# A change to a kernel

A Trainium2 kernel in Tile. Each change is traced through the code before it is run; then its result is given, and at the end why.

## The inputs

From the reference program:

~~~python
D_MODEL = 1024
BATCH = 1
SEQ = 512
DEPTH = 2
DEC_BATCH = 8
DEC_SEQ = 8
PAST_LEN = 256
PAGE_SIZE = 128
A_WIDTH = D_MODEL // 2
B_WIDTH = D_MODEL - A_WIDTH
HEAD_DIM = 64
FOX_HEADS = A_WIDTH // HEAD_DIM
Q_BLOCK = 128
FORGET_BIAS = 3.0
RG_BLOCKS = 8
RG_BD = B_WIDTH // RG_BLOCKS
RG_CONV = 4
RG_C = 8.0
POOL_WINDOWS = (2, 4, 8, 16)
POOL_GROUPS = len(POOL_WINDOWS)
POOL_GD = D_MODEL // POOL_GROUPS
POOL_BUF = max(POOL_WINDOWS) - 1
D_FF = 3 * D_MODEL
FFN_CONV = 3
N_AB_LAYERS = (DEPTH + 1) // 2
N_POOL_LAYERS = DEPTH // 2
IN_SPLITS = (A_WIDTH, 2 * A_WIDTH, 3 * A_WIDTH, 3 * A_WIDTH + FOX_HEADS, 3 * A_WIDTH + FOX_HEADS + B_WIDTH)
IN_WIDTH = 3 * A_WIDTH + FOX_HEADS + 2 * B_WIDTH
EPS = 1e-6
NEG = -1e30
kernel_name = "fox_rglru_pool_convffn_step"
~~~

The reference program's inputs, by name, type and shape:

~~~text
x_prompt: float32 [1, 512, 1024]
x_sample: float32 [8, 8, 1024]
cache_k: float32 [1, 20, 128, 8, 64]
cache_v: float32 [1, 20, 128, 8, 64]
cache_logf: float32 [1, 20, 128, 8]
state_rg_h: float32 [1, 8, 512]
state_rg_conv: float32 [1, 8, 3, 512]
state_pool: float32 [1, 8, 15, 1024]
state_ffn_conv: float32 [2, 8, 2, 6144]
page_table: int32 [8, 2]
norm_mix: float32 [2, 1024]
norm_ffn: float32 [2, 1024]
ab_w_in: float32 [1, 1024, 2568]
ab_b_f: float32 [1, 8]
ab_q_gain: float32 [1, 64]
ab_k_gain: float32 [1, 64]
ab_conv_w: float32 [1, 4, 512]
ab_conv_b: float32 [1, 512]
ab_w_a: float32 [1, 8, 64, 64]
ab_b_a: float32 [1, 512]
ab_w_x: float32 [1, 8, 64, 64]
ab_b_x: float32 [1, 512]
ab_lambda: float32 [1, 512]
ab_w_out: float32 [1, 1024, 1024]
pool_w: float32 [1, 4, 256, 256]
pool_scale: float32 [1, 1024]
ffn_w_up: float32 [2, 1024, 6144]
ffn_conv_w: float32 [2, 3, 6144]
ffn_conv_b: float32 [2, 6144]
ffn_w_down: float32 [2, 3072, 1024]
~~~

## The kernel

This version passes the check below. Parts that the changes do not touch are left out, as marked.

~~~python
from collections import deque
from contextlib import ExitStack
import concourse.bass as bass
import concourse.tile as tile
from concourse import mybir
from concourse.masks import make_identity
F32 = mybir.dt.float32
F32R = mybir.dt.float32r
BF16 = mybir.dt.bfloat16
I32 = mybir.dt.int32
AF = mybir.ActivationFunctionType
ALU = mybir.AluOpType
AX = mybir.AxisListType
PSUM = bass.MemoryType.PSUM
MUL, ADD, SUB = ALU.mult, ALU.add, ALU.subtract
P = 128
D = 1024
NP = 512
NB = 8
NT = 8
NS = NB * NT
T = NP + NS
HT = T // 2
H = 8
DH = 64
DFF = 3072
NEG = -1e30
# ... lines 28 to 37 left out
class Trunk:
    def __init__(self, tc, ctx, I, O):
        self.tc, self.nc, self.ctx, self.I, self.O = tc, tc.nc, ctx, I, O
        self.pool = lambda name, **kw: ctx.enter_context(tc.tile_pool(name=name, **kw))
        self.const = self.pool("const", bufs=1)
# ... lines 43 to 45 left out
        self.sm = self.pool("sm", bufs=2)
        self.mm = self.pool("mm", bufs=8, space=PSUM)
        self.pre, self.bg = deque(), deque()
    def tick(self):
        q = self.pre or self.bg
        if q:
            q.popleft()()
    def flush(self):
        while self.pre or self.bg:
            self.tick()
    def bank(self):
        return self.mm.tile([P, 512], F32, name="mmb", tag="mm")
    def rsqrt(self, out, v, shape):
        nc = self.nc
        it = self.sm.tile(shape, I32, name="rsq_i", tag=f"rsqi{shape[1]}")
        a = self.sm.tile(shape, F32, name="rsq_a", tag=f"rsqa{shape[1]}")
        nc.vector.tensor_scalar(it, v.bitcast(I32), 1, None, ALU.logical_shift_right)
# ... lines 63 to 69 left out
    def logsigmoid(self, out, z, shape, tag):
        nc, sm = self.nc, self.sm
        e = sm.tile(shape, F32, name="lse", tag="lse" + tag)
        s = sm.tile(shape, F32, name="lss", tag="lss" + tag)
        s2 = sm.tile(shape, F32, name="lss2", tag="lss2" + tag)
        p = sm.tile(shape, F32, name="lsp", tag="lsp" + tag)
        nc.vector.tensor_scalar(e, z, -1.0, None, MUL)
        nc.vector.tensor_tensor(e, e, z, ALU.min)
        nc.scalar.activation(e, e, AF.Exp)
        nc.vector.tensor_scalar(s, e, 2.0, None, ADD)
        nc.vector.reciprocal(s, s)
        nc.vector.tensor_tensor(s, s, e, MUL)
        nc.vector.tensor_tensor(s2, s, s, MUL)
        terms = [2.0 / (2 * n + 1) for n in range(9)]
        nc.vector.tensor_scalar(p, s2, terms[8], terms[7], MUL, ADD)
        for n in range(6, -1, -1):
            nc.vector.tensor_tensor(p, p, s2, MUL)
            nc.vector.tensor_scalar(p, p, terms[n], None, ADD)
        nc.vector.tensor_tensor(p, p, s, MUL)
        nc.vector.scalar_tensor_tensor(out, z, 0.0, p, ALU.min, SUB)
# ... lines 90 to 94 left out
    def split(self, v, k, n):
# ... lines 96 to 98 left out
        self.nc.scalar.copy(hi, v)
        self.nc.vector.tensor_tensor(lo, v, hi.bitcast(F32), SUB)
        return hi, lo
    def mm3(self, whi, wlo, xs, K, first=0):
        nc = self.nc
        ps = (self.bank(), self.bank())
        for n in range(K):
            k = (n + first) % K
            xh, xl = xs(k)
            for j, (w, x) in enumerate(((whi, xh), (whi, xl), (wlo, xh))):
# ... lines 109 to 113 left out
    def setup(self):
        nc, I, const = self.nc, self.I, self.const
        self.ident = const.tile([P, P], F32, name="ident")
        make_identity(nc, self.ident)
        self.ones = const.tile([P, P], F32, name="ones")
        nc.gpsimd.memset(self.ones, 1.0)
        self.identb = const.tile([P, P], BF16, name="identb")
        nc.vector.tensor_copy(self.identb, self.ident)
        self.triu = const.tile([P, P], F32, name="triu")
        nc.gpsimd.affine_select(self.triu, self.ones, pattern=[[1, P]], compare_op=ALU.is_ge, fill=0.0,
                                base=0, channel_multiplier=-1)
        self.tril = const.tile([P, 2, P], F32, name="tril")
# ... lines 126 to 135 stand in the diff
                (I["ab_b_a"][0].rearrange("(c p) -> c p", p=P), 4),
# ... lines 137 to 198 stand in the diff
    def rstd(self, ssq):
        nc = self.nc
        def one():
            s = ssq()
            v = self.sm.tile([P, 5], F32, name="nv", tag="nv")
            nc.vector.tensor_scalar(v, s, 1.0 / D, EPS, MUL, ADD)
            self.rt = self.sm.tile([P, 5], F32, name="rt", tag="rt")
            self.rsqrt(self.rt, v, [P, 5])
        def two():
            rt = self.rt
            rb = self.rb = self.res.tile([P, T], F32, name="rb", tag="rb", bufs=1)
            pa, pb = self.bank(), self.bank()
            for i in range(5):
                n = P if i < 4 else NS
                dg = self.sm.tile([P, P], F32, name="dg", tag="dg", bufs=2)
                nc.vector.tensor_scalar(dg[0:n, 0:n], self.ident[0:n, 0:n], rt[0:n, i:i + 1], None, MUL)
                dst = pa[:, i * P:(i + 1) * P] if i < 4 else pb[:, 0:NS]
                nc.tensor.matmul(dst, self.ones[0:n, :], dg[0:n, 0:n], start=True, stop=True)
            nc.scalar.copy(rb[:, 0:NP], pa)
            nc.scalar.copy(rb[:, NP:T], pb[:, 0:NS])
        self.pre.append(one)
        self.pre.append(two)
    def half(self, nm, c):
        return self.res.tile([P, 4, T], F32R, name=nm, tag=nm + "AB"[c], bufs=1)
# ... lines 223 to 229 left out
    def xg_chunk(self, c, g):
# ... lines 231 to 234 left out
        nc.vector.scalar_tensor_tensor(xl, x, g, xh.bitcast(F32), MUL, SUB)
# ... lines 236 to 238 left out
        else:
            sq = self.sm.tile([P, T], F32, name="sq", tag="sq", bufs=2)
            nc.scalar.activation(sq, x, AF.Square)
            nc.vector.tensor_tensor(self.sqacc[:, 0:T], self.sqacc[:, 0:T], sq, ADD)
    def xg_end(self):
        nc = self.nc
        sqacc = self.sqacc
        def ssq():
            ps = self.bank()
            for i in range(6):
                a, b, r = (i * P, i * P + P, 0) if i < 4 else (NP, T, (i - 4) * NS)
                nc.tensor.matmul(ps[r:r + b - a, min(i, 4):min(i, 4) + 1], sqacc[:, a:b], self.ones[:, 0:1], start=True, stop=True)
            return ps[:, 0:5]
        self.rstd(ssq)
    def xs(self, k):
        return self.xgh[k // 4][:, k % 4, :], self.xgl[k // 4][:, k % 4, :]
    def load_x(self):
        nc, I = self.nc, self.I
        self.xT = self.res.tile([P, 8, T], F32, name="xT")
        self.sqacc = None
        self.new_xg()
        ssq = self.sm.tile([P, 5], F32, name="ssq", tag="ssq", bufs=1)
        gm = self.const.tile([P, 16], F32, name="gm")
        self.g_mix = lambda l, c: gm[:, l * 8 + c:l * 8 + c + 1]
        with self.tc.tile_pool(name="xin", bufs=1) as xp:
# ... lines 264 to 278 stand in the diff
                nc.tensor.transpose(gp[:, 0:16], gr, self.ident[0:16, 0:16])
                nc.scalar.copy(gm, gp[:, 0:16])
                for c in range(8):
                    ps = self.bank()
                    cs = slice(c * P, (c + 1) * P)
                    for i in range(4):
                        nc.tensor.transpose(ps[:, i * P:(i + 1) * P], xt[:, i, cs], self.ident)
                    nc.tensor.transpose(sp[:, c * NS:(c + 1) * NS], xt[0:NS, 4, cs], self.ident[0:NS, 0:NS])
                    g = self.g_mix(0, c)
                    xh, xl = self.xs(c)
                    nc.scalar.activation(xh[:, 0:NP], ps, AF.Identity, scale=g)
                    nc.vector.scalar_tensor_tensor(xl[:, 0:NP], ps, g, xh[:, 0:NP].bitcast(F32), MUL, SUB)
                    (nc.scalar.copy if c % 2 else nc.vector.tensor_copy)(self.xT[:, c, 0:NP], ps)
                    if c % 4 == 3:
                        c0 = c - 3
                        nc.scalar.copy(self.xT[:, c0:c + 1, NP:T], sp[:, c0 * NS:(c + 1) * NS].rearrange("p (c t) -> p c t", c=4))
                        for k in range(c0, c + 1):
                            g = self.g_mix(0, k)
                            x = self.xT[:, k, NP:T]
# ... lines 298 to 304 stand in the diff
                nc.scalar.activation(j[0:n, :], xt[0:n, i, :], AF.Square, accum_out=ssq[0:n, i:i + 1])
        self.rstd(lambda: ssq)
    def mixer_ab(self):
        nc, I, O, tc = self.nc, self.I, self.O, self.tc
        V, A, G, PE = nc.vector, nc.scalar, nc.gpsimd, nc.tensor
        w_in = I["ab_w_in"][0].rearrange("(k p) n -> p k n", p=P)
        with tc.tile_pool(name="mix", bufs=1) as mp:
            lf = mp.tile([P, 5, H], F32, name="lf")
            qT = [mp.tile([P, 4, NP], F32R, name=f"qT{e}") for e in range(2)]
            kT = [mp.tile([P, 4, NP], F32R, name=f"kT{e}") for e in range(2)]
            cq = mp.tile([P, 2, NP], F32R, name="cq")
            ck = mp.tile([P, 2, NP], F32R, name="ck")
            qn = mp.tile([P, 4, NS], F32, name="qn")
            kn = mp.tile([P, 4, NS], F32, name="kn")
# ... lines 319 to 335 stand in the diff
                    bg.append(lambda: rg.conv(3))
                    bg.append(lambda: rg.gate(3))
                    ps = self.proj_tok(w_in, 512)
                    rg.branch(0)
                    self.qk_norm(0, "k", ps, mp, kT, kn)
                    rg.branch(1)
                    rg.scan()
                    ps = self.proj_tok(w_in, 0)
                    rg.branch(2)
                    self.qk_norm(1, "k", ps, mp, kT, kn)
                    rg.branch(3)
                    self.qk_norm(0, "q", ps, mp, qT, qn)
# ... lines 348 to 353 stand in the diff
                ah, al = self.half("xh", 0), self.half("xl", 0)
                vh, vl = [self.half(n, 1).rearrange("p c t -> p (c t)")[:, 0:2048].rearrange("p (i d) -> p i d", i=4)
                          for n in ("xh", "xl")]
                vt = mp.tile([P, 5, 512], F32, name="vt", tag="X")
                for i in range(4):
                    sc = self.rt[:, i:i + 1]
                    A.activation(vh[:, i, :], pv[i], AF.Identity, scale=sc)
                    A.activation(vt[:, i, :], pv[i], AF.Identity, scale=sc)
                    V.tensor_tensor(vl[:, i, :], vt[:, i, :], vh[:, i, :].bitcast(F32), SUB)
                A.activation(vs, pv[4][0:NS, :], AF.Identity, scale=self.rt[0:NS, 4:5])
                nc.sync.dma_start(O["v_p"][0, 0].rearrange("(i p) h d -> p i (h d)", p=P), vt[:, 0:4, :])
                nc.sync.dma_start(O["v_s"][0].rearrange("b t h d -> (b t) (h d)"), vs)
                self.out_proj(lambda k: (yh[:, k, :], yl[:, k, :]), 4, range(8))
            self.attention(mp, qT, kT, cq, ck, vh, vl, qn, kn, vs, lf, ah, al)
# ... lines 368 to 371 left out
    def forget(self, w_in):
        nc = self.nc
        V, PE = nc.vector, nc.tensor
        wf = self.sm.tile([P, 8, H], F32, name="wf", tag="wf", bufs=1)
        nc.sync.dma_start(wf, w_in[:, :, 1536:1544])
        wf2 = self.sm.tile([P, 8, 2, H], F32R, name="wf2", tag="wf2", bufs=1)
        V.tensor_copy(wf2[:, :, 0, :], wf)
        V.tensor_tensor(wf2[:, :, 1, :], wf, wf2[:, :, 0, :].bitcast(F32), SUB)
        pf = (self.bank(), self.bank())
        for k in range(8):
            for j, x in enumerate(self.xs(k)):
                for hf in range(2):
                    PE.matmul(pf[hf][0:16, 0:HT], wf2[:, k].rearrange("p a h -> p (a h)"),
                              x[:, hf * HT:(hf + 1) * HT], start=(k == 0 and j == 0), stop=(k == 7 and j == 1))
        return pf
    def gates(self, mp, pf, lf, cq, ck):
        nc, O = self.nc, self.O
        V, A, G, PE = nc.vector, nc.scalar, nc.gpsimd, nc.tensor
        fT = self.res.tile([16, T], F32, name="fT", tag="sqacc", bufs=1)
        for hf in range(2):
            A.copy(fT[:, hf * HT:(hf + 1) * HT], pf[hf][0:16, 0:HT])
        def logf():
            ft = self.bank()
            for i in range(6):
                a, b, r = (i * P, i * P + P, 0) if i < 4 else (NP, T, (i - 4) * NS)
                j = min(i, 4) * 16
                PE.matmul(ft[r:r + b - a, j:j + 16], fT[:, a:b], self.ident[0:16, 0:16], start=True, stop=True)
            fsb = self.sm.tile([P, 5, 2, H], F32, name="fsb", tag="fsb", bufs=1)
            A.copy(fsb, ft[:, 0:80].rearrange("p (i a h) -> p i a h", i=5, a=2))
            z = self.sm.tile([P, 5, H], F32, name="z", tag="z", bufs=1)
            V.tensor_tensor(z, fsb[:, :, 0, :], fsb[:, :, 1, :], ADD)
            V.tensor_tensor(z, z, self.rt.unsqueeze(2).to_broadcast([P, 5, H]), MUL)
            V.tensor_tensor(z, z, self.rowb[:, 128:136].unsqueeze(1).to_broadcast([P, 5, H]), ADD)
            self.logsigmoid(lf.rearrange("p i h -> p (i h)"), z.rearrange("p i h -> p (i h)"), [P, 40], "40")
            nc.sync.dma_start(O["logf_p"][0, 0].rearrange("(i p) h -> p i h", p=P), lf[:, 0:4, :])
            nc.sync.dma_start(O["logf_s"][0].rearrange("b t h -> (b t) h"), lf[0:NS, 4, :])
        ct = mp.tile([P, 2, 4, 2, 4, 32], F32, name="ct", tag="X")
        def sums():
            pc = self.bank()
            for i in range(4):
                for j in range(i + 1):
                    PE.matmul(pc[:, i * H:(i + 1) * H], self.triu if j == i else self.ones, lf[:, j, :],
                              start=(j == 0), stop=(j == i))
            chi = self.sm.tile([P, 32], F32R, name="chi", tag="chi", bufs=1)
            V.tensor_copy(chi, pc[:, 0:32])
            G.memset(ct, 0.0)
            G.memset(ct[:, 0, :, :, :, 0:2], 1.0)
            G.memset(ct[:, 1, :, :, :, 2:4], 1.0)
            v4 = lambda t: t.rearrange("p (i t j) -> p i t j", i=4, t=2)
            V.tensor_copy(ct[:, 0, :, :, :, 2], v4(chi.bitcast(F32)))
            V.tensor_tensor(ct[:, 0, :, :, :, 3], v4(pc[:, 0:32]), v4(chi.bitcast(F32)), SUB)
            G.tensor_scalar(ct[:, 1, :, :, :, 0:2], ct[:, 0, :, :, :, 2:4], -1.0, None, MUL)
        def rows():
            for a, dst in ((0, cq), (1, ck)):
                for t in range(2):
                    ps = self.bank()
# ... lines 428 to 434 stand in the diff
        for kq in range(2):
            r = self.raw(w_in[:, kq * 4:(kq + 1) * 4, c0:c0 + 512], 4, 512)
            for kk in range(2):
                hi, lo = self.split(r[:, kk * 2:(kk + 1) * 2, :], 2, 512)
                for k2 in range(2):
                    k = kq * 4 + kk * 2 + k2
                    xh, xl = self.xs(k)
                    for j, (x, w) in enumerate(((xh, hi), (xl, hi), (xh, lo))):
                        for i in range(5):
                            n = P if i < 4 else NS
# ... lines 445 to 448 left out
    def qk_norm(self, part, name, ps, mp, dT, dn):
        nc, O = self.nc, self.O
        V, A, G, PE = nc.vector, nc.scalar, nc.gpsimd, nc.tensor
        if part == 0:
            X = self.X = mp.tile([P, 5, 512], F32, name="X", tag="X")
            gain = self.rowb[:, 0:64] if name == "q" else self.rowb[:, 64:128]
            ss = self.sm.tile([P, 40], F32, name="ss", tag="ss")
            G.memset(ss, 1.0)
            for i in range(5):
                n = P if i < 4 else NS
                sc = self.rt[0:n, i:i + 1]
                sq = self.sm.tile([P, 512], F32, name="qsq", tag="sq", bufs=2)
                A.activation(X[0:n, i, :], ps[i][0:n, :], AF.Identity, scale=sc)
                A.activation(sq[0:n], ps[i][0:n, :], AF.Square, scale=sc)
                V.tensor_reduce(ss[0:n, i * H:(i + 1) * H], sq[0:n].rearrange("p (h d) -> p h d", h=H), AX.X, ADD)
            V.tensor_scalar(ss, ss, 1.0 / DH, EPS, MUL, ADD)
            rs = self.sm.tile([P, 40], F32, name="rs", tag="rs")
            self.rsqrt(rs, ss, [P, 40])
            for i in range(5):
                n = P if i < 4 else NS
                d3 = X[0:n, i, :].rearrange("p (h d) -> p h d", h=H)
                V.tensor_tensor(d3, d3, rs[0:n, i * H:(i + 1) * H].unsqueeze(2).to_broadcast([n, H, DH]), MUL)
                V.tensor_tensor(d3, d3, gain[0:n].unsqueeze(1).to_broadcast([n, H, DH]), MUL)
            if name == "k":
                nc.sync.dma_start(O["k_p"][0, 0].rearrange("(i p) h d -> p i (h d)", p=P), X[:, 0:4, :])
                nc.sync.dma_start(O["k_s"][0].rearrange("b t h d -> (b t) (h d)"), X[0:NS, 4, :])
            return
        X = self.X
        for c in range(4):
            cs = slice(c * P, (c + 1) * P)
            pt = self.bank()
            for i in range(4):
                PE.transpose(pt[:, i * P:(i + 1) * P], X[:, i, cs], self.ident)
            A.copy(dT[0][:, c, :], pt)
            V.tensor_tensor(dT[1][:, c, :], pt, dT[0][:, c, :].bitcast(F32), SUB)
        pt = self.bank()
        for c in range(4):
            PE.transpose(pt[:, c * NS:(c + 1) * NS], X[0:NS, 4, c * P:(c + 1) * P], self.ident[0:NS, 0:NS])
        A.copy(dn, pt[:, 0:256].rearrange("p (c t) -> p c t", c=4))
    def out_proj(self, xs, k0, order, after=None):
        w = self.I["ab_w_out"][0].rearrange("(k p) n -> p k n", p=P)
        for m in order:
# ... lines 491 to 495 left out
            s = slice(m % 2 * P, m % 2 * P + P)
# ... lines 497 to 503 left out
    def attention(self, mp, qT, kT, cq, ck, vh, vl, qn, kn, vs, lf, ah, al):
        nc, I = self.nc, self.I
        V, A, G, PE = nc.vector, nc.scalar, nc.gpsimd, nc.tensor
        with self.tc.tile_pool(name="at", bufs=2) as ap:
            eb = mp.tile([P, 5, 512], F32, name="eb", tag="X")
            cnt = [0]
            obank = {}
            def p_scores(c, i):
                n = (i + 1) * P
                qs = slice(i * P, n)
                es = []
                for e in range(2):
                    h = 2 * c + e
                    r = slice(e * 64, (e + 1) * 64)
# ... lines 518 to 524 left out
                    st = ap.tile([P, 4], F32, name="st", tag="st", bufs=4)
# ... lines 526 to 614 left out
            def s_scores(pr, bd, bn):
# ... lines 616 to 628 left out
                for e in range(2):
                    b = pr * 2 + e
                    r = slice(e * 64, (e + 1) * 64)
                    for g in range(2):
                        kp = page(ckv, 2 * b + g, "kp", 2)
                        tp = self.bank()
# ... lines 635 to 644 left out
                st = ap.tile([P, 4], F32, name="sst", tag="sst")
# ... lines 646 to 651 left out
            def s_out(pr, x, vp, o):
                tp = self.bank()
# ... lines 654 to 667 left out
            def s_end(o):
# ... lines 669 to 672 left out
                for e in range(2):
                    r = slice(e * 64, (e + 1) * 64)
                    src = o[r].rearrange("p (c b e q) -> p c b e q", c=4, b=8, e=2)[:, :, :, e, :]
                    for c in range(4):
                        dh, dl = [b8(t[r, c, NP:T]) for t in (ah, al)]
                        A.copy(dh, src[:, c])
                        V.tensor_tensor(dl, src[:, c], dh.bitcast(F32), SUB)
# ... lines 680 to 682 left out
            sq = None
            units = [(c, i) for c in range(4) for i in (2, 3, 0, 1)]
            for n in range(len(units) + 2):
# ... lines 686 to 688 left out
                if n % 4 == 1 and n < 16:
                    sq = (n // 4, *s_scores(n // 4, bd, bn))
# ... lines 691 to 693 left out
                if n % 4 == 3 and sq:
                    if so is None:
                        so = self.bank()
                    s_out(*sq, so)
                    sq = None
                q1, q2 = nxt, t2
            s_end(so)
    def pool_setup(self, pb):
        nc, I = self.nc, self.I
        V, A, G, PE = nc.vector, nc.scalar, nc.gpsimd, nc.tensor
# ... lines 704 to 714 left out
        for g in range(4):
# ... lines 716 to 719 left out
            G.affine_select(t, t, pattern=[[1, BW]], compare_op=ALU.is_ge, fill=0.0, base=0, channel_multiplier=-1)
            G.affine_select(t, t, pattern=[[-1, BW]], compare_op=ALU.is_ge, fill=0.0, base=w - 1, channel_multiplier=1)
# ... lines 722 to 724 left out
            for x in (t, f):
                G.tensor_tensor(x[:, 0:P], x[:, 0:P], self.ident, SUB)
            V.tensor_copy(self.band[:, g], t)
            V.tensor_copy(self.bfh[:, g], f)
            V.tensor_tensor(self.bfl[:, g], f, self.bfh[:, g].bitcast(F32), SUB)
            s = pb.tile([P, NB, NT], F32, name="bst", tag="bst")
            G.memset(s, 1.0 / w)
            G.affine_select(s, s, pattern=[[8, NB], [1, NT]], compare_op=ALU.is_ge, fill=0.0, base=0, channel_multiplier=-1)
            G.affine_select(s, s, pattern=[[-8, NB], [0, NT]], compare_op=ALU.is_ge, fill=0.0, base=0, channel_multiplier=1)
            if w < NT:
                G.affine_select(s, s, pattern=[[-8, NB], [-1, NT]], compare_op=ALU.is_ge, fill=0.0, base=w - 1, channel_multiplier=1)
            sv = s.rearrange("p b t -> p (b t)")[0:NS]
            G.tensor_tensor(sv, sv, self.ident[0:NS, 0:NS], SUB)
# ... lines 738 to 740 left out
            G.affine_select(s, s, pattern=[[-15, NB], [-1, NT]], compare_op=ALU.is_ge, fill=0.0, base=w - 16, channel_multiplier=1)
            G.affine_select(s, s, pattern=[[15, NB], [0, NT]], compare_op=ALU.is_ge, fill=0.0, base=14, channel_multiplier=-1)
            V.tensor_copy(self.bp[:, g], s.rearrange("p b t -> p (b t)")[0:120])
    def pool_states(self, fp, a):
        nc = self.nc
        st = fp.tile([120, 512], F32, name="pst", tag="tl")
        nc.sync.dma_start(st, self.I["state_pool"][0].rearrange("b j d -> (b j) d")[:, a * 512:(a + 1) * 512])
        tp = self.bank()
        for c in range(4):
            nc.tensor.transpose(tp[:, c * 120:(c + 1) * 120], st[:, c * P:(c + 1) * P], self.ident[0:120, 0:120])
        s = slice(a * 4, a * 4 + 4)
        tv = tp[:, 0:480].rearrange("p (c r) -> p c r", c=4)
        nc.scalar.copy(self.ph[:, s], tv)
        nc.vector.tensor_tensor(self.pl[:, s], tv, self.ph[:, s].bitcast(F32), SUB)
    def mixer_pool(self, pb):
# ... lines 756 to 762 stand in the diff
            def tail():
                for c in range(8):
                    V.scalar_tensor_tensor(xn[:, c, :], xn[:, c, :], self.g_mix(1, c), self.rb[:, NP - 16:T], MUL, MUL)
                for a in range(2):
                    tp = self.bank()
                    for c in range(4):
                        PE.transpose(tp[0:80, c * P:(c + 1) * P], xn[:, a * 4 + c, :], self.ident)
                    A.copy(tls[:, a * 512:(a + 1) * 512], tp[0:80])
                nc.sync.dma_start(O["pool_p"][0, 0], tls[1:16])
                for b in range(NB):
                    nc.sync.dma_start(O["pool_s"][0, b, 7:15, :], tls[16 + 8 * b:24 + 8 * b])
            G.tensor_copy(xn, self.xT[:, :, NP - 16:T])
            zps = {}
            def mix(g):
                r = self.raw(I["pool_w"][0, g].rearrange("(k p) n -> p k n", p=P), 2, 256)
                hi, lo = self.split(r, 2, 256)
                zps[g] = [self.bank() for _ in range(3)]
                for i in range(6):
                    n = (P, P, P, P, NS, 120)[i]
                    ps = zps[g][i // 2][0:n, i % 2 * 256:i % 2 * 256 + 256]
                    for k in range(2):
# ... lines 784 to 788 left out
                        for j, (x, w) in enumerate(((xh, hi), (xl, hi), (xh, lo))):
                            PE.matmul(ps, x, w[:, k, :], start=(k == 0 and j == 0), stop=(k == 1 and j == 2))
            def evac(g):
                zh = pp.tile([P, 6, 256], F32R, name="zh", tag="zh")
                zl = pp.tile([P, 6, 256], F32R, name="zl", tag="zl")
                for i in range(6):
# ... lines 795 to 797 left out
                    if i < 5:
                        A.activation(zi, ps, AF.Identity, scale=self.rt[0:n, i:i + 1])
                        V.scalar_tensor_tensor(zl[0:n, i, :], ps, self.rt[0:n, i:i + 1], zi.bitcast(F32), MUL, SUB)
                    else:
                        A.copy(zi, ps)
                        V.tensor_tensor(zl[0:n, i, :], ps, zi.bitcast(F32), SUB)
                return zh, zl
            def pool(g, zh, zl):
                for m in range(2):
                    c = g * 2 + m
                    ms = slice(m * P, (m + 1) * P)
                    ps, sp = self.bank(), self.bank()
                    for i in range(4):
                        e = min(NP, i * P + 144)
                        d = slice(0, e - i * P)
# ... lines 813 to 816 left out
                        for j, (z, b) in enumerate(prods):
                            PE.matmul(ps[:, i * P:e], z[:, i, ms], b[:, g, d], start=(i == 0 and j == 0),
                                      stop=(i == 3 and j == 1), skip_group_check=True)
                    for j, (n, i, b) in enumerate(((NS, 4, self.bs), (120, 5, self.bp))):
                        for jj, z in enumerate((zh, zl)):
# ... lines 822 to 845 left out
    def ffn(self, l, after, first=0):
        nc, I, O = self.nc, self.I, self.O
        V, A, G, PE = nc.vector, nc.scalar, nc.gpsimd, nc.tensor
# ... lines 849 to 854 left out
        with self.tc.tile_pool(name="ff", bufs=2) as fp:
            stT = fp.tile([P, 48, 16], F32, name="fstT", bufs=1)
            def states(a):
                st = fp.tile([18, 512], F32, name="fst", tag="tl")
                nc.sync.dma_start(st[0:16], so[:, a * 512:(a + 1) * 512])
                tp = self.bank()
                for c in range(4):
                    PE.transpose(tp[:, c * 16:(c + 1) * 16], st[0:16, c * P:(c + 1) * P], self.ident[0:16, 0:16])
                A.copy(stT[:, a * 4:(a + 1) * 4, :], tp[:, 0:64].rearrange("p (c r) -> p c r", c=4))
# ... lines 864 to 873 left out
            def up_pair(i):
# ... lines 875 to 884 left out
                for s in range(2):
# ... lines 886 to 900 left out
                    ts.append(tt)
                tg, tv = ts
                A.activation(tg[:, 0:592], tg[:, 0:592], AF.Gelu_apprx_tanh)
                hf_ = self.sm.tile([P, T], F32, name="hf", tag="sq", bufs=2)
# ... lines 905 to 908 left out
                A.copy(hh, hf_)
                V.tensor_tensor(hl, hf_, hh.bitcast(F32), SUB)
                hs[i] = (hh, hl)
            def tails(q, s):
                tp = self.bank()
                for j in range(4):
                    PE.transpose(tp[0:18, j * P:(j + 1) * P], uts[q][:, s, j, :], self.ident)
                tl = fp.tile([18, 512], F32, name="tl", tag="tl")
                A.copy(tl, tp[0:18])
                cs = slice(s * DFF + q * 512, s * DFF + (q + 1) * 512)
                nc.sync.dma_start(O["ffn_conv_p"][l, 0, :, cs], tl[0:2])
# ... lines 920 to 930 left out
            for i in range(24):
                up_pair(i)
                if i % 4 == 3:
                    for s in range(2):
                        self.bg.append(lambda q=i // 4, s=s: tails(q, s))
# ... lines 936 to 939 left out
    def finish(self, yp):
        nc, O = self.nc, self.O
        def out(m):
            ps = self.bank()
            for i in range(4):
                nc.tensor.transpose(ps[:, i * P:(i + 1) * P], self.xT[:, m, i * P:(i + 1) * P], self.ident)
            y = yp.tile([P, 4, P], F32, name="y", tag="y")
            nc.scalar.copy(y, ps.rearrange("p (i d) -> p i d", i=4))
            nc.sync.dma_start(O["y_p"][0].rearrange("(i p) d -> p i d", p=P)[:, :, m * P:(m + 1) * P], y)
            p2 = self.bank()
            nc.tensor.transpose(p2[0:NS, 0:P], self.xT[:, m, NP:T], self.ident)
            y2 = yp.tile([NS, P], F32, name="y2", tag="y2")
            nc.scalar.copy(y2, p2[0:NS, 0:P])
            nc.sync.dma_start(O["y_s"].rearrange("b t d -> (b t) d")[:, m * P:(m + 1) * P], y2)
        def after(m):
            if m is not None:
                self.bg.append(lambda: out(m))
# ... lines 957 to 959 left out
    def run(self):
        self.load_x()
        self.mixer_ab()
        with self.tc.tile_pool(name="pb", bufs=1) as pb:
# ... lines 964 to 968 left out
        with self.tc.tile_pool(name="fin", bufs=2) as yp:
            self.ffn(1, self.finish(yp))
class RG:
    W = 600
    @staticmethod
    def samp(t, o, n):
        return t[:, 515 + o:515 + o + 88].rearrange("p (b j) -> p b j", j=11)[:, :, 0:n]
    def __init__(self, k, w_in, rp, yp):
        nc, I = k.nc, k.I
        W = self.W
        self.k, self.w_in, self.rp, self.yp = k, w_in, rp, yp
        self.a = yp.tile([P, 4, W + 12], F32, name="a_", tag="yA")
        self.xc = yp.tile([P, 4, W + 12], F32, name="xc", tag="yB")
# ... lines 982 to 991 stand in the diff
                nc.tensor.transpose(stp[:, c * 32:(c + 1) * 32], st[:, c * P:(c + 1) * P], k.ident[0:32, 0:32])
            nc.scalar.copy(self.stT, stp[:, 0:128].rearrange("p (c r) -> p c r", c=4))
        self.states = states
    def cols(self, c, c0):
        k = self.k
        if c % 2 == 0:
            self.raws[c0] = k.raw(self.w_in[:, :, c0 + c * P:c0 + (c + 2) * P], 8, 256)
        hi, lo = k.split(self.raws[c0][:, :, c % 2 * P:c % 2 * P + P], 8, P)
        return k.mm3(hi, lo, k.xs, 8)
    def proj(self, c):
        self.ps[c] = self.cols(c, 1544)
    def conv(self, c):
# ... lines 1004 to 1015 stand in the diff
        V.tensor_tensor(samp(xe, 3, 8), ps[1][:, NP - HT:HT].rearrange("p (b j) -> p b j", j=8),
                        rb[:, NP:T].rearrange("p (b j) -> p b j", j=8), MUL)
        G.memset(xe[:, 0:3], 0.0)
        G.tensor_copy(samp(xe, 0, 3), self.stT[:, c, 0:24].rearrange("p (b j) -> p b j", j=3))
        G.tensor_copy(self.xt[:, c, :].rearrange("p (b j) -> p b j", j=3),
                      xe[:, 512:611].rearrange("p (b j) -> p b j", j=11)[:, :, 0:3])
        x = self.xc[:, c, 0:W]
# ... lines 1023 to 1030 stand in the diff
        V.tensor_tensor(xcl, x, xch.bitcast(F32), SUB)
        self.xch[c] = xch, xcl
    def gate(self, c):
        k, nc, rp = self.k, self.k.nc, self.rp
        W, PE = self.W, nc.tensor
        x = self.xc[:, c, 0:W]
        xch, xcl = self.xch[c]
        wb = self.wb[c]
        it = rp.tile([P, W], F32, name="it", tag="it")
        for a, (dst, bias) in enumerate(((self.a[:, c, 0:W], k.ba), (it, k.bx))):
            for hf in range(2):
                pg = k.bank()
                s = slice(hf * 300, (hf + 1) * 300)
                PE.matmul(pg[:, 0:300], wb[:, 0, a, :], xch[:, s], start=True, stop=False)
                PE.matmul(pg[:, 0:300], wb[:, 0, a, :], xcl[:, s], start=False, stop=False)
                PE.matmul(pg[:, 0:300], wb[:, 1, a, :], xch[:, s], start=False, stop=True)
                nc.scalar.activation(dst[:, s], pg[:, 0:300], AF.Sigmoid, bias=bias(c))
        nc.vector.tensor_tensor(x, x, it, MUL)
    def scan(self):
        k, nc, rp = self.k, self.k.nc, self.rp
        V, A = nc.vector, nc.scalar
        W, sq, xc, stT = self.W, self.sq, self.xc, self.stT
        for c in range(4):
            a, q = self.a[:, c, 0:W], sq[:, c, 0:W]
            th = rp.tile([P, W], F32, name="th", tag="it")
            A.activation(th, a, AF.Tanh, scale=k.s8n[:, c:c + 1])
            A.activation(a, a, AF.Exp, scale=k.s8[:, c:c + 1])
            A.activation(q, a, AF.Square)
            V.scalar_tensor_tensor(q, q, 1.0, th, ADD, MUL)
        A.activation(sq[:, :, 0:W], sq[:, :, 0:W], AF.Sqrt)
        for c in range(4):
            V.tensor_tensor(xc[:, c, 0:W], xc[:, c, 0:W], sq[:, c, 0:W], MUL)
            V.tensor_tensor_scan(sq[:, c, 0:NP], self.a[:, c, 0:NP], xc[:, c, 0:NP], 0.0, MUL, ADD)
        s4 = lambda t, j: t[:, :, 515 + j:515 + j + 88].rearrange("p c (b j) -> p c b j", j=11)[:, :, :, 0]
        prev = stT[:, :, 24:32]
        for t in range(NT):
            V.tensor_tensor(s4(sq, t), s4(self.a, t), prev, MUL)
            V.tensor_tensor(s4(sq, t), s4(sq, t), s4(xc, t), ADD)
            prev = s4(sq, t)
        self.hl = rp.tile([P, 4, 9], F32, name="hl")
        A.copy(self.hl[:, :, 0:1], sq[:, :, NP - 1:NP])
        A.copy(self.hl[:, :, 1:9], prev)
    def ends(self):
        k, nc, O, rp = self.k, self.k.nc, self.k.O, self.rp
        def conv_end():
            tlp = k.bank()
            for c in range(4):
                nc.tensor.transpose(tlp[0:27, c * P:(c + 1) * P], self.xt[:, c, :], k.ident)
            tls = rp.tile([27, 512], F32, name="tls", tag="it")
            nc.scalar.copy(tls, tlp[0:27, :])
            nc.sync.dma_start(O["rg_conv_p"][0, 0], tls[0:3])
            nc.sync.dma_start(O["rg_conv_s"][0].rearrange("b j c -> (b j) c"), tls[3:27])
        def h_end():
            htp = k.bank()
            for c in range(4):
                nc.tensor.transpose(htp[0:9, c * P:(c + 1) * P], self.hl[:, c, :], k.ident)
            hts = rp.tile([9, 512], F32, name="hts", tag="it")
            nc.scalar.copy(hts, htp[0:9, :])
            nc.sync.dma_start(O["rg_h_p"][0], hts[0:1])
            nc.sync.dma_start(O["rg_h_s"][0], hts[1:9])
        k.bg.extend([conv_end, h_end])
    def branch(self, c):
        k, rp = self.k, self.rp
        ps = self.cols(c, 2056)
        gt = self.pr[c] = rp.tile([P, T], F32, name="gt", tag=("xe", "xe", "xch", "xcl")[c], bufs=(2, 2, 1, 1)[c])
        for hf in range(2):
            s = slice(hf * HT, (hf + 1) * HT)
            k.nc.vector.tensor_tensor(gt[:, s], ps[hf][:, 0:HT], k.rb[:, s], MUL)
    def out(self):
        k, yp = self.k, self.yp
        V, A = k.nc.vector, k.nc.scalar
        yh = yp.tile([P, 4, T], F32R, name="yh", tag="yA")
        yl = yp.tile([P, 4, T], F32R, name="yl", tag="yB")
# ... lines 1104 to 1106 left out
        for c in range(4):
            g = self.pr[c]
            V.tensor_tensor(g[:, 0:NP], self.sq[:, c, 0:NP], g[:, 0:NP], MUL)
            V.tensor_tensor(b8(g[:, NP:T]), self.samp(self.sq[:, c], 0, 8), b8(g[:, NP:T]), MUL)
            A.copy(yh[:, c, :], g)
            V.tensor_tensor(yl[:, c, :], g, yh[:, c, :].bitcast(F32), SUB)
# ... lines 1113 to 1120 left out
def kernel(**inputs):
# ... lines 1122 to 1125 left out
    arrays, I, O = {}, {}, {}
    for name in INS:
        a = np.ascontiguousarray(inputs[name])
        arrays["in_" + name] = a
        I[name] = nc.dram_tensor("in_" + name, a.shape, mybir.dt.from_np(a.dtype), kind="ExternalInput").ap()
    for name, shape in OUTS:
        O[name] = nc.dram_tensor("out_" + name, shape, F32, kind="ExternalOutput").ap()
# ... lines 1133 to 1136 left out
~~~

## The check

Each version is built for the chip and then run in the instruction-level simulator with its race detector on. The run must end, and the outputs must be finite and agree with the reference within bounds. A version can fail by a data race, a semaphore race, a deadlock, NaN or inf, wrong values, a read of memory that it has not written, or a refusal by the build. The simulator fills memory that was never written with NaN and refuses most reads of bytes that still belong to an earlier tile. Tile gives a tile its slot at its first write; tiles of one tag take their slots in the order in which the code first writes them, while other ready work may be reordered; a deadlock over slots is found when the kernel is built. The race detector takes semaphore waits and drains, with what follows from them, as order. Queue order serves between TensorE's matmuls and transposes, except in the row-tile case below; on another engine it does not order a compute instruction's write after an earlier compute instruction's read, whatever the distance. It also counts as data races, when nothing orders them, two engines on one PSUM bank and 32-partition quadrant, reads included; two matmuls from different row tiles of one tiling mode into one bank and quadrant; and two Pool instructions in which different Q7 cores both read or both write the same 16 partitions, the cores being counted from each operand's start partition. A wait on an engine's compute instruction covers its earlier compute instructions. Most reads of SBUF or PSUM bytes last written under another tensor's name are refused, padding included.

## Change 1, to the kernel above

~~~diff
--- before.py
+++ after.py
@@ -126,10 +126,19 @@
         nc.gpsimd.memset(self.tril[:, 0, :], 1.0)
         nc.gpsimd.affine_select(self.tril[:, 1, :], self.ones, pattern=[[-1, P]], compare_op=ALU.is_gt, fill=0.0,
                                 base=0, channel_multiplier=1)
-    def param_loads(self, tp):
+        mk = self.sm.tile([P, P], F32, name="mk", tag="dg", bufs=2)
+        nc.gpsimd.memset(mk, 0.0)
+        nc.gpsimd.affine_select(mk, mk, pattern=[[-1, P]], compare_op=ALU.is_ge, fill=NEG,
+                                base=0, channel_multiplier=1)
+        self.maskb = const.tile([P, P], BF16, name="maskb")
+        nc.vector.tensor_copy(self.maskb, mk)
+        self.pi = const.tile([P, 16], I32, name="pi")
+        nc.gpsimd.iota(self.pi, pattern=[[0, 16]], base=0, channel_multiplier=1)
+    def param_loads(self):
         nc, I = self.nc, self.I
-        rows = self.rows = tp.tile([P, 4, P], F32, name="rows")
-        more = self.more = tp.tile([P, P], F32, name="more")
+        dma = nc.sync.dma_start
+        more = self.more = self.sm.tile([P, 296], F32, name="more", tag="sq", bufs=2)
+        rows = self.rows = self.sm.tile([P, 4, P], F32, name="rows", tag="sq", bufs=2)
         srcs = [(I["norm_ffn"].rearrange("l (c p) -> (l c) p", p=P), 16),
                 (I["ab_conv_w"][0].rearrange("j (c p) -> (j c) p", p=P), 16),
                 (I["ab_conv_b"][0].rearrange("(c p) -> c p", p=P), 4),
@@ -137,62 +146,51 @@
                 (I["ab_b_x"][0].rearrange("(c p) -> c p", p=P), 4),
                 (I["ab_lambda"][0].rearrange("(c p) -> c p", p=P), 4),
                 (I["pool_scale"][0].rearrange("(c p) -> c p", p=P), 8)]
-        row = self.row = tp.tile([1, 152], F32, name="row")
-        pt = self.pt = tp.tile([1, 16], I32, name="pt")
         o = 0
         for s, n in srcs:
-            nc.gpsimd.dma_start(more[o:o + n, :], s)
+            dma(more[o:o + n, 0:P], s)
             o += n
-        nc.gpsimd.dma_start(row[:, 0:64], I["ab_q_gain"])
-        nc.gpsimd.dma_start(row[:, 64:128], I["ab_k_gain"])
-        nc.gpsimd.dma_start(row[:, 128:136], I["ab_b_f"])
-        nc.gpsimd.dma_start(pt, I["page_table"].rearrange("b c -> (b c)").unsqueeze(0))
+        dma(more[0:1, 128:192], I["ab_q_gain"])
+        dma(more[0:1, 192:256], I["ab_k_gain"])
+        dma(more[0:1, 256:264], I["ab_b_f"])
+        dma(more[0:1, 280:296].bitcast(I32), I["page_table"].rearrange("b c -> (b c)").unsqueeze(0))
         cw = I["ffn_conv_w"].rearrange("l j (c p) -> (l j c) p", p=P)
         for a in range(3):
-            nc.gpsimd.dma_start(rows[0:96, a, :], cw[a * 96:(a + 1) * 96])
-        nc.gpsimd.dma_start(rows[0:96, 3, :], I["ffn_conv_b"].rearrange("l (c p) -> (l c) p", p=P))
-    def params(self, tp):
-        nc, I, const = self.nc, self.I, self.const
-        mk = tp.tile([P, P], F32, name="mk")
-        nc.gpsimd.memset(mk, 0.0)
-        nc.gpsimd.affine_select(mk, mk, pattern=[[-1, P]], compare_op=ALU.is_ge, fill=NEG,
-                                base=0, channel_multiplier=1)
-        self.maskb = const.tile([P, P], BF16, name="maskb")
-        nc.vector.tensor_copy(self.maskb, mk)
-        self.par = const.tile([P, 56 + 96 * 4], F32, name="par")
-        ps = self.bank()
-        nc.tensor.transpose(ps[:, 0:56], self.more[0:56, :], self.ident[0:56, 0:56])
-        for a in range(4):
-            nc.tensor.transpose(ps[:, 56 + 96 * a:152 + 96 * a], self.rows[0:96, a, :], self.ident[0:96, 0:96])
-        nc.scalar.copy(self.par, ps[:, 0:440])
+            dma(rows[0:96, a, :], cw[a * 96:(a + 1) * 96])
+        dma(rows[0:96, 3, :], I["ffn_conv_b"].rearrange("l (c p) -> (l c) p", p=P))
+        self.par = self.const.tile([P, 56 + 96 * 4], F32, name="par")
         col = lambda o: (lambda j: self.par[:, o + j:o + j + 1])
         g_ffn = col(0)
         self.g_ffn = lambda l, c: g_ffn(l * 8 + c)
         cwc = col(16)
         self.cw = lambda j, c: cwc(j * 4 + c)
         self.cb, self.ba, self.bx = col(32), col(36), col(40)
-        self.lam = self.par[:, 44:48]
         self.psc = col(48)
         fw, fb = col(56), col(56 + 288)
         self.fw = lambda l, j, c: fw((l * 3 + j) * 48 + c)
         self.fb = lambda l, c: fb(l * 48 + c)
-        row = self.row
-        nc.vector.tensor_copy(row[:, 136:152], self.pt)
+    def params(self):
+        nc, const = self.nc, self.const
+        more, rows = self.more, self.rows
         ps = self.bank()
-        nc.tensor.matmul(ps[:, 0:152], self.ones[0:1, :], row, start=True, stop=True)
+        nc.tensor.transpose(ps[:, 0:56], more[0:56, 0:P], self.ident[0:56, 0:56])
+        for a in range(4):
+            nc.tensor.transpose(ps[:, 56 + 96 * a:152 + 96 * a], rows[0:96, a, :], self.ident[0:96, 0:96])
+        nc.scalar.copy(self.par, ps[:, 0:440])
+        nc.vector.tensor_copy(more[0:1, 264:280], more[0:1, 280:296].bitcast(I32))
+        ps = self.bank()
+        nc.tensor.matmul(ps[:, 0:152], self.ones[0:1, :], more[0:1, 128:280], start=True, stop=True)
         self.rowb = const.tile([P, 152], F32, name="rowb")
         nc.vector.tensor_copy(self.rowb, ps[:, 0:152])
         nc.vector.tensor_scalar(self.rowb[:, 0:64], self.rowb[:, 0:64], DH ** -0.5, None, MUL)
-        pi = const.tile([P, 16], I32, name="pi")
-        nc.gpsimd.iota(pi, pattern=[[0, 16]], base=0, channel_multiplier=1)
         pf = const.tile([P, 16], F32, name="pf")
-        nc.vector.tensor_copy(pf, pi)
+        nc.vector.tensor_copy(pf, self.pi)
         self.pidx = const.tile([P, 16], I32, name="pidx")
         nc.vector.scalar_tensor_tensor(self.pidx, self.rowb[:, 136:152], float(P), pf, MUL, ADD)
         self.s8 = const.tile([P, 4], F32, name="s8")
         self.s8n = const.tile([P, 4], F32, name="s8n")
         def s8():
-            self.logsigmoid(self.s8, self.lam, [P, 4], "4")
+            self.logsigmoid(self.s8, self.par[:, 44:48], [P, 4], "4")
             nc.vector.tensor_scalar(self.s8, self.s8, 8.0, None, MUL)
             nc.vector.tensor_scalar(self.s8n, self.s8, -1.0, None, MUL)
         self.bg.append(s8)
@@ -264,15 +262,14 @@
             gr = xp.tile([16, P], F32, name="gr")
             nc.scalar.dma_start(gr, I["norm_mix"].rearrange("l (c p) -> (l c) p", p=P))
             xt = xp.tile([P, 5, D], F32, name="xt")
-            for a in range(2):
-                s = slice(a * 512, (a + 1) * 512)
-                for i in range(2):
-                    nc.sync.dma_start(xt[:, 2 * i:2 * i + 2, s],
-                                      I["x_prompt"][0].rearrange("(i p) d -> p i d", p=P)[:, 2 * i:2 * i + 2, s])
-                nc.sync.dma_start(xt[0:NS, 4, s], I["x_sample"].rearrange("b t d -> (b t) d")[:, s])
+            for a in range(4):
+                s = slice(a * 256, (a + 1) * 256)
+                nc.sync.dma_start(xt[:, 0:4, s], I["x_prompt"][0].rearrange("(i p) d -> p i d", p=P)[:, :, s])
+                if a % 2 == 0:
+                    s = slice(a * 256, (a + 2) * 256)
+                    nc.sync.dma_start(xt[0:NS, 4, s], I["x_sample"].rearrange("b t d -> (b t) d")[:, s])
             self.setup()
-            self.param_loads(xp)
-            nc.gpsimd.memset(ssq, 0.0)
+            nc.vector.memset(ssq, 0.0)
             sp = self.bank()
             with self.tc.high_priority():
                 gp = self.bank()
@@ -298,7 +295,6 @@
                             xh, xl = self.xs(k)
                             nc.vector.tensor_scalar(xh[:, NP:T], x, g, None, MUL)
                             nc.vector.scalar_tensor_tensor(xl[:, NP:T], x, g, xh[:, NP:T].bitcast(F32), MUL, SUB)
-            self.params(xp)
             for i in range(5):
                 n = P if i < 4 else NS
                 j = xp.tile([P, D], F32, name="junk")
@@ -319,17 +315,21 @@
             bg = self.bg
             with tc.tile_pool(name="yy", bufs=1) as yp:
                 with tc.tile_pool(name="rg", bufs=1) as rp:
+                    rg = RG(self, w_in, rp, yp)
+                    rg.proj(0)
+                    self.param_loads()
                     pf = self.forget(w_in)
-                    rg = RG(self, w_in, rp, yp)
-                    self.gates(mp, pf, lf, cq, ck)
-                    rg.proj(0)
+                    rg.loads()
+                    self.params()
                     rg.proj(1)
+                    sums = self.gates(mp, pf, lf, cq, ck)
                     rg.states()
                     rg.conv(0)
                     rg.proj(2)
                     rg.gate(0)
                     rg.conv(1)
                     rg.proj(3)
+                    nc.sync.dma_start(O["pool_s"][0, :, 0:7, :], I["state_pool"][0, :, 8:15, :])
                     rg.gate(1)
                     rg.conv(2)
                     bg.append(lambda: rg.gate(2))
@@ -348,6 +348,7 @@
                     rg.ends()
                     yh, yl = rg.out()
                     bg.append(lambda: self.qk_norm(1, "q", ps, mp, qT, qn))
+                    bg.extend(sums)
                     pv = self.proj_tok(w_in, 1024)
                     self.flush()
                 vs = mp.tile([NS, 512], F32, name="vs")
@@ -428,7 +429,8 @@
                     for i in range(4):
                         PE.transpose(ps[:, i * P:(i + 1) * P], ct[:, a, i, t].rearrange("p j r -> p (j r)"), self.ident)
                     A.copy(dst[:, t, :], ps)
-        self.bg.extend([logf, sums, rows])
+        self.bg.append(logf)
+        return [sums, rows]
     def proj_tok(self, w_in, c0):
         PE = self.nc.tensor
         ps = [self.bank() for _ in range(5)]
@@ -756,7 +758,6 @@
         nc, I, O = self.nc, self.I, self.O
         V, A, G, PE = nc.vector, nc.scalar, nc.gpsimd, nc.tensor
         with self.tc.tile_pool(name="pm", bufs=2) as pp:
-            nc.scalar.dma_start(O["pool_s"][0, :, 0:7, :], I["state_pool"][0, :, 8:15, :])
             xn = pp.tile([P, 8, 80], F32, name="xn", bufs=1)
             tls = pp.tile([80, D], F32, name="ptls", bufs=1)
             hx = [self.xs(k) for k in range(8)]
@@ -982,10 +983,19 @@
         self.xt = rp.tile([P, 4, 27], F32, name="xt")
         self.sq = rp.tile([P, 4, W + 12], F32, name="sq")
         self.ps, self.pr, self.xch, self.wb, self.raws = {}, {}, {}, {}, {}
+        self.stT = rp.tile([P, 4, 32], F32, name="stT")
+    def loads(self):
+        k, nc, I, rp = self.k, self.k.nc, self.k.I, self.rp
         st = rp.tile([32, 512], F32, name="st", tag="it")
-        nc.scalar.dma_start(st[0:24], I["state_rg_conv"][0].rearrange("b j c -> (b j) c"))
-        nc.scalar.dma_start(st[24:32], I["state_rg_h"][0])
-        self.stT = rp.tile([P, 4, 32], F32, name="stT")
+        nc.sync.dma_start(st[0:24], I["state_rg_conv"][0].rearrange("b j c -> (b j) c"))
+        nc.sync.dma_start(st[24:32], I["state_rg_h"][0])
+        self.wall = k.sm.tile([P, 2, 4, 64], F32, name="wall", tag="sq", bufs=2)
+        for a, nm in enumerate(("ab_w_a", "ab_w_x")):
+            nc.sync.dma_start(self.wall[:, a], I[nm][0].rearrange("(c e) i j -> (e i) c j", e=2))
+        self.wbt = [rp.tile([P, 2, 2, P], F32R, name=f"wb{j}") for j in range(2)]
+        for t in self.wbt:
+            nc.gpsimd.tensor_scalar(t.rearrange("p a b j -> p (a b) j"), k.ones.unsqueeze(1).to_broadcast([P, 4, P]),
+                                    0.0, None, MUL)
         def states():
             stp = k.bank()
             for c in range(4):
@@ -1004,12 +1014,7 @@
         k, nc, I, rp = self.k, self.k.nc, self.k.I, self.rp
         V, A, G = nc.vector, nc.scalar, nc.gpsimd
         W, samp, ps, rb = self.W, self.samp, self.ps[c], self.k.rb
-        wd = k.sm.tile([P, 2, P], F32, name="wd", tag="sq", bufs=2)
-        G.memset(wd, 0.0)
-        for a, nm in enumerate(("ab_w_a", "ab_w_x")):
-            for e in range(2):
-                nc.sync.dma_start(wd[e * 64:(e + 1) * 64, a, e * 64:(e + 1) * 64], I[nm][0, 2 * c + e])
-        wb = self.wb[c] = rp.tile([P, 2, 2, P], F32R, name="wb", tag="wb", bufs=2)
+        wb = self.wb[c] = self.wbt[c % 2]
         xe = rp.tile([P, 612], F32, name="xe", tag="xe", bufs=2)
         V.tensor_tensor(xe[:, 3:3 + HT], ps[0][:, 0:HT], rb[:, 0:HT], MUL)
         V.tensor_tensor(xe[:, 3 + HT:515], ps[1][:, 0:NP - HT], rb[:, HT:NP], MUL)
@@ -1023,8 +1028,11 @@
         A.activation(x, xe[:, 0:W], AF.Identity, scale=k.cw(0, c), bias=k.cb(c))
         for j in range(1, 4):
             V.scalar_tensor_tensor(x, xe[:, j:j + W], k.cw(j, c), x, MUL, ADD)
-        A.copy(wb[:, 0], wd)
-        V.tensor_tensor(wb[:, 1], wd, wb[:, 0].bitcast(F32), SUB)
+        for e in range(2):
+            r = slice(e * 64, (e + 1) * 64)
+            w = self.wall[r, :, c, :]
+            A.copy(wb[r, 0, :, r], w)
+            V.tensor_tensor(wb[r, 1, :, r], w, wb[r, 0, :, r].bitcast(F32), SUB)
         xch = rp.tile([P, W], F32R, name="xch", tag="xch")
         xcl = rp.tile([P, W], F32R, name="xcl", tag="xcl")
         A.copy(xch, x)
~~~

### Trace

1. The hunks, in order.
- setup: gains `mk` (pool `sm`, tag "dg"), `maskb`, and the `pi` iota. `more` [P,296] and `rows` [P,4,P] move to `sm`, tag "sq", bufs=2.
- param_loads/params: the DMAs move from gpsimd to sync. `row` and `pt` fold into `more[0:1,128:296]`. `par` is declared in param_loads and written in params.
- load_x: x DMAs in 256-column slices, `ssq` memset on VectorE, param_loads removed.
- load_x: `self.params(xp)` removed.
- mixer_ab: new order RG, proj(0), param_loads, forget, loads, params, proj(1), gates. The pool_s DMA moves here.
- mixer_ab: `bg.extend(sums)` before the V projection.
- gates: queues only `logf`, returns `[sums, rows]`.
- mixer_pool: pool_s DMA removed.
- RG.loads: `st`, `wall` [P,2,4,64] (tag "sq"), and two `wbt` tiles zeroed on GpSimd.
- conv: `wd` removed, `wb = wbt[c % 2]`.
- conv: diagonal blocks copied from `wall`.

2. x loads. a=0..3 cover `xt[:, 0:4]` columns 0:1024. a=0 and a=2 cover the sample columns 0:512 and 512:1024. Every byte that the transposes read is written.

3. Layout of `more`. Rows o run 16+16+4+4+4+4+8 = 56, matching `more[0:56, 0:P]`. On partition 0, gains fill 128:256 and b_f fills 256:264. The page table lands in 280:296 as I32 on both sides, so the sync DMA does not cast. `tensor_copy(more[0:1, 264:280], ...)` converts it to F32. The matmul reads 128:280, which is 152 columns, all written. In `rowb` the offsets are 0:64, 64:128, 128:136 and 136:152, the same ones that qk_norm, logf and pidx read.

4. Tag "sq", two slots. Order of first writes: `more` (slot 0), `rows` (slot 1), then `wall` in `rg.loads()`. Does `wall` wait on readers that wait on it? `more` is released after the params transposes, the copy and the matmul. None of these reads `wall`. They need PSUM banks.
Bank count, 8 slots: proj(0) holds 2 until conv(0), `pf` holds 2 until gates, rstd's `two` takes pa and pb and frees them by its copies, and params takes 2. The peak is 8, and later tiles then reuse the freed ones. No cycle arises here, since Tile may order params ahead of the `wall` DMAs.

5. How long does `wall` live? Its last reader is conv(3), queued by `bg.append(lambda: rg.conv(3))` and popped during `proj_tok(w_in, 512)`. The next "sq" user is `qsq` in `qk_norm(0, "k")`, five tiles written later. Each is released by its own `tensor_reduce`. conv(3) reads ps[3], `rb`, `stT` and `par`, and no `qsq`. At worst `qsq` cycles through one slot for a while. The largest "sq" tile remains [P,T] at 2304 bytes; `rows` and `wall` are 2048 bytes each. Slot size is unchanged.

6. `wall` source. `"(c e) i j -> (e i) c j"`: block 2c+e, row i. With e stride 4096 and i stride 64 over 64 rows, (e i) merges into one dim of stride 64 and count 128. c has stride 8192. The destination `wall[:, a]` is [P,4,64]. So `wall[r, :, c, :]` with r = e*64.. holds block 2c+e for both a, which is what the old DMA placed in `wd[e*64.., a, e*64..]`.

7. `wbt` zeroing. `nc.gpsimd.tensor_scalar(t..., ones broadcast [P,4,P], 0.0, None, MUL)` writes all 4×128 elements per partition as F32R. Both operands are SBUF and start at partition 0, so each Q7 core stays on its own 16 partitions. `ones` was written by a Pool memset from partition 0, with the same mapping. Is an F32R output legal on GpSimd? The Trainium skill does not say. The operand memory, partitions and shape break no stated rule. This stays the open risk.

8. Reuse of `wbt`. Trace order is conv(0) [wbt0], gate(0), conv(1) [wbt1], gate(1), conv(2) [wbt0], then gate(2), conv(3) [wbt1], gate(3) from `bg`, first in first out. gate(0) is traced before conv(2), and gate(1) before conv(3). Each overwrite therefore follows the last read, and Tile records that dependency on the tile. Off-diagonal blocks keep their zeros. For e=1, `w` and `wb[r,0,:,r]` both start at partition 64, so the two SBUF inputs share a start quadrant.

9. Deferred closures. `pre` holds `one` and `two`. `self.rb` and `self.rt` exist only after they run. The tick lines of mm3 are left out. proj(0) and proj(1) precede conv(0), as in the old order, and `gates` takes no `rt` outside `logf`. `s8` is appended in params, after `A.copy(self.par, ...)` is traced, so it reads written bytes. `logf` is appended after params, so `rowb` exists. `s8` is first in `bg`, and proj(1) to proj(3) come long before `scan`. `g_mix` comes from `gm`, so load_x needs nothing from `par`.

10. Tag "X" in `mp`, bufs=1. `ct` is declared in gates but first written in `sums`. New order: X(k), X(q), ct, vt. `bg` at that point holds conv_end, h_end, qk_norm(1,"q"), sums, rows. qk_norm(1,"q") is the last reader of X(q) and is popped before `G.memset(ct, 0.0)`. `rows` reads `ct` by the flush, before `vt` is written. The slot passes along cleanly.

11. Banks during `proj_tok(w_in, 1024)`. `pv` holds 5 banks until the activations after the flush, which leaves 3. qk_norm part 1, `pc` and the four `ps` of `rows` are each freed by their own copies. `pc` is read by `V.tensor_tensor(ct[...3]...)`, which needs ct's slot. That slot needs the X(q) transposes, which need banks, and those are first written before `pc` in tag order. The `pv` evacuation into `vt` needs `ct` released. `rows` can run on the 3 free banks without `pv`, so the chain is acyclic. `cq` and `ck` are written before attention reads them.

12. Tag "it". `st` is written in loads and read by `states`, which is traced before gate(0) writes `it`. `pf` is now held across params and proj(1): 2+2+2 banks plus params' 2 in turn gives 8. conv(0) frees two before proj(2) completes its need, and the gates copies free `pf`. `fT` takes tag "sqacc", and `sqacc` is None in load_x.

13. pool_s DMA. DRAM to DRAM into rows 0:7. The later tail writes rows 7:15, so the two are disjoint. `mk` on tag "dg" is read only in setup, ahead of rstd's `dg` tiles. SBUF growth is small: `wbt` equals the old two `wb` slots, and `pi` existed before.

14. Weighing. No fault was traced on any schedule. The riskiest new access is the rewrite of `wbt[0]` in conv(2), closed by `rg.gate(0)` standing before it in trace order. The remaining exposure is the build's treatment of the GpSimd F32R write, and the tight eight-bank count around params. The forecast is a pass.

Verdict before the run: it passes the check (chance of passing: 62 in 100).

### Result

The version passed the check.

## Why change 1 passed

A near version read memory that it had not written, or went out of bounds:

~~~text
RuntimeError: Attempt to read data for sbuf tensor stT_243 (id: 41) accessed memory that's uninitialized
~~~

From that version to this one:

~~~diff
--- before.py
+++ after.py
@@ -324,4 +324,5 @@
                     rg.proj(1)
                     sums = self.gates(mp, pf, lf, cq, ck)
+                    rg.states()
                     rg.conv(0)
                     rg.proj(2)
@@ -1001,5 +1002,5 @@
                 nc.tensor.transpose(stp[:, c * 32:(c + 1) * 32], st[:, c * P:(c + 1) * P], k.ident[0:32, 0:32])
             nc.scalar.copy(self.stT, stp[:, 0:128].rearrange("p (c r) -> p c r", c=4))
-        k.bg.append(states)
+        self.states = states
     def cols(self, c, c0):
         k = self.k
~~~

The tightest place is the first read of `stT`. In conv, `G.tensor_copy(samp(xe, 0, 3), self.stT[:, c, 0:24]...)` reads it. Its only writer is `nc.scalar.copy(self.stT, stp[:, 0:128]...)` inside `states`. The rule comes from the code: dependencies follow the order in which instructions are traced, and a closure in `bg` is traced only when `tick` pops it, one per call and after `pre` is empty.

In this version `self.states = states` and the direct call `rg.states()` just before `rg.conv(0)` put the write ahead of every reader, whatever the number of ticks. The copy fills 4×32 columns, which covers conv's 0:24 and scan's 24:32.

The near version had `k.bg.append(states)` and no direct call. Its message names the tensor: "sbuf tensor stT_243 ... uninitialized". The closure was therefore not traced before the first read, likely the copy in conv(0); the message does not name the instruction. The tick lines of mm3 are left out, so the number of pops before conv(0) cannot be counted. Both `rg.states()` and `self.states = states` already stood in the kernel before change 1, and the change kept them while moving `st` into `loads`. Behaviour on the chip: not run.

The trace in hindsight. No single step decided it; steps 8, 10 and 11 closed the `wbt`, tag "X" and bank risks. Step 12 placed `states` only against gate(0) and never checked who writes `stT` before conv(0), the risk the near version exposed. The sizes in step 5, 2304 bytes for [P,T] and 2048 bytes each for `rows` and `wall`, are right (576×4, 512×4). Step 9 rested on the left-out tick lines of mm3; the line of mm3 that the bank counts of steps 4 and 12 use, `ps = (self.bank(), self.bank())`, is printed. The result settles that the build accepts the GpSimd F32R write and finds no slot deadlock; the chip is not run.

To carry over. When a change reorders setup around a queue of deferred closures, list each tile whose only writer is a closure, such as `stT`, and confirm that a direct call or a countable number of pops traces it before the first reader.
